# A change to a kernel

A Trainium2 kernel in Tile for eight cores. Each change is traced through the code before it is run; then its result is given, and at the end why.

## The inputs

From the reference program:

~~~python
D_MODEL = 1024
BATCH = 1
SEQ = 1024
DEPTH = 1
CHUNK = 64
EPS = 1e-6
D_MIX = D_MODEL
CONV_K = 4
SSD_HEADS = 8
SSD_HEAD_DIM = 64
SSD_DIM = SSD_HEADS * SSD_HEAD_DIM
SSD_GROUPS = 2
SSD_STATE = 128
SSD_CONV_DIM = SSD_DIM + 2 * SSD_GROUPS * SSD_STATE
ATT_HEADS = 4
ATT_KV_HEADS = 2
ATT_HEAD_DIM = 64
ATT_DIM = ATT_HEADS * ATT_HEAD_DIM
ATT_KV_DIM = ATT_KV_HEADS * ATT_HEAD_DIM
WINDOW = 128
WIN_CHUNKS = WINDOW // CHUNK
GDN_HEADS = 4
GDN_HEAD_K = 64
GDN_HEAD_V = 64
GDN_KDIM = GDN_HEADS * GDN_HEAD_K
GDN_DIM = GDN_HEADS * GDN_HEAD_V
GDN_CONV_DIM = 2 * GDN_KDIM + GDN_DIM
FF = ((8 * D_MODEL // 3 + 255) // 256) * 256
IN_SIZES = (ATT_DIM, ATT_KV_DIM, ATT_KV_DIM,
            SSD_DIM, SSD_CONV_DIM, SSD_HEADS,
            GDN_CONV_DIM, GDN_DIM, GDN_HEADS, GDN_HEADS)
IN_COLS = sum(IN_SIZES)
kernel_name = "hybrid_ssd_swa_gdn_sandwich_block"
_drawn_inputs = setup_float32
def setup_float32(seed: int = 0) -> dict:
    key = jax.random.key(0)
    ks = jax.random.split(key, 24)
    L = DEPTH
    def nrm(k, shape, scale):
        return jax.random.normal(k, shape, jnp.float32) * scale
    def gain(k, shape):
        return 1.0 + 0.05 * jax.random.normal(k, shape, jnp.float32)
    def dt_bias_init(k, shape):
        u = jax.random.uniform(k, shape, jnp.float32, math.log(1e-3), math.log(1e-1))
        dtv = jnp.exp(u)
        return dtv + jnp.log(-jnp.expm1(-dtv))
    def a_log_init(k, shape):
        return jnp.log(jax.random.uniform(k, shape, jnp.float32, 1.0, 16.0))
    return {
        "x": nrm(ks[0], (BATCH, SEQ, D_MODEL), 1.0),
        "pre_mix_norm": gain(ks[1], (L, D_MODEL)),
        "post_mix_norm": gain(ks[2], (L, D_MODEL)),
        "pre_ffn_norm": gain(ks[3], (L, D_MODEL)),
        "post_ffn_norm": gain(ks[4], (L, D_MODEL)),
        "w_in": nrm(ks[5], (L, D_MODEL, IN_COLS), D_MODEL ** -0.5),
        "w_out": nrm(ks[6], (L, D_MIX, D_MODEL), D_MIX ** -0.5),
        "attn_sinks": nrm(ks[7], (L, ATT_HEADS), 0.5),
        "ssd_conv_w": nrm(ks[8], (L, CONV_K, SSD_CONV_DIM), CONV_K ** -0.5),
        "ssd_conv_b": nrm(ks[9], (L, SSD_CONV_DIM), 0.01),
        "ssd_dt_bias": dt_bias_init(ks[10], (L, SSD_HEADS)),
        "ssd_A_log": a_log_init(ks[11], (L, SSD_HEADS)),
        "ssd_D": 1.0 + 0.1 * jax.random.normal(ks[12], (L, SSD_HEADS), jnp.float32),
        "ssd_norm_w": gain(ks[13], (L, SSD_DIM)),
        "gdn_conv_w": nrm(ks[14], (L, CONV_K, GDN_CONV_DIM), CONV_K ** -0.5),
        "gdn_dt_bias": dt_bias_init(ks[15], (L, GDN_HEADS)),
        "gdn_A_log": a_log_init(ks[16], (L, GDN_HEADS)),
        "gdn_norm_w": gain(ks[17], (L, GDN_HEAD_V)),
        "ffn_w_gate": nrm(ks[18], (L, D_MODEL, FF), D_MODEL ** -0.5),
        "ffn_w_up": nrm(ks[19], (L, D_MODEL, FF), D_MODEL ** -0.5),
        "ffn_w_down": nrm(ks[20], (L, FF, D_MODEL), FF ** -0.5),
    }
def setup_float32(seed=0):
    import zlib
    import numpy as np
    out = dict(_drawn_inputs(seed))
    spreads = {}
    factors = {'attn_sinks': 64.0,
     'ssd_conv_b': 5.464,
     'gdn_dt_bias': 34.68,
     'gdn_norm_w': 3.663,
     'gdn_A_log': 8.0}
    for name, (base, spread) in spreads.items():
        noise = np.random.default_rng([zlib.crc32(name.encode()), seed]).standard_normal(out[name].shape)
        drawn = base * np.exp(spread * noise) if base else spread * noise
        out[name] = __import__('jax').numpy.asarray(drawn.astype(out[name].dtype))
    for name, factor in factors.items():
        out[name] = (out[name] * factor).astype(out[name].dtype)
    return out
def setup_inputs():
    return {k: jnp.asarray(v).astype(jnp.bfloat16) for k, v in setup_float32(0).items()}
~~~

## The kernel

This version passes the check below. Parts that the changes do not touch are left out, as marked.

~~~python
import numpy as np
import ml_dtypes
import concourse.bass as bass
import concourse.tile as tile
from concourse import mybir
from concourse.replica_groups import PhysicalAddress, get_dma_mask_from_physical, logical_to_physical_core_id
BF = mybir.dt.bfloat16
F32 = mybir.dt.float32
ACT = mybir.ActivationFunctionType
ALU = mybir.AluOpType
AX = mybir.AxisListType
EPS = 1e-6
NEG = -30000.0
GROUPS = [list(range(8))]
NK = 8
FF = 2816
NF = FF // 128
def input_shard_spec():
    return {}
def _tables():
    i = np.arange(128)
    cols = []
# ... lines 23 to 51 left out
NCST = 6 * 128 + 7 * 64
def kernel(tc: tile.TileContext, ins: dict, outs: list) -> None:
# ... lines 54 to 60 left out
    V, S, G, PE = nc.vector, nc.scalar, nc.gpsimd, nc.tensor
    from contextlib import ExitStack
    with ExitStack() as es:
        P = es.enter_context(tc.sbuf_pool(name="pers", bufs=1))
        PSP = es.enter_context(tc.psum_pool(name="ps", bufs=1))
        cnt = [0]
        PSB = {"ps": 4, "gz": 4}
        def ps(shape, dt=F32, tag="ps"):
            cnt[0] += 1
            return PSP.tile(shape, dt, tag=tag, name=f"ps{cnt[0]}", bufs=PSB[tag])
        def T(shape, dt=BF, name=None, tag=None, bufs=1):
            cnt[0] += 1
            return P.tile(shape, dt, name=f"{name or 't'}_{cnt[0]}", tag=tag or name or f"t{cnt[0]}", bufs=bufs)
        def slot(name):
            return T([128, 8192], name=name, tag="ring", bufs=5)
        es.enter_context(tc.manual_schedule(engines={mybir.EngineType.PE, mybir.EngineType.Activation, mybir.EngineType.DVE, mybir.EngineType.SP}))
# ... lines 77 to 79 left out
        g1z = wg1[:, 6144:8192].rearrange("p (k c) -> p k c", k=8)
# ... lines 81 to 112 left out
        nc.sync.dma_start(out=cst[:, 768:NCST], in_=const_d[:, 768:NCST])
        ws1 = slot("ws1")
        s1 = ws1[:, 0:8192].rearrange("p (k c) -> p k c", k=8)
        nc.sync.dma_start(out=s1[:, :, 512:768], in_=win[:, :, 1536:1792])
        nc.sync.dma_start(out=g1[:, :, 0:256], in_=win[:, :, 2056:2312])
        nc.sync.dma_start(out=s1[:, :, 0:512], in_=win[:, :, 1024:1536])
        nc.sync.dma_start(out=s1[:, :, 768:1024], in_=win[:, :, 1792:2048])
        nc.sync.dma_start(out=g1z, in_=win[:, :, 2824:3080])
        V.memset(prb[:], 0.0)
        nc.sync.dma_start(out=scl[:, 28:36], in_=ins["ssd_D"][0, :].partition_broadcast(128))
        nc.sync.dma_start(out=scl[:, 24:28], in_=ins["attn_sinks"][0, :].partition_broadcast(128))
        wa1 = slot("wa1")
        a1 = wa1[:, 0:8192].rearrange("p (k c) -> p k c", k=8)
        for j in range(2):
            for g in range(2):
                nc.sync.dma_start(out=a1[:, :, j * 128 + g * 64:j * 128 + g * 64 + 64], in_=win[:, :, (2 * g + j) * 64:(2 * g + j) * 64 + 64])
        nc.sync.dma_start(out=a1[:, :, 256:512], in_=win[:, :, 256:512])
        nc.sync.dma_start(out=a1[:, :, 512:1024], in_=win[:, :, 512:1024])
        attb = T([128, 1024], name="attb")
        nc.sync.dma_start(out=attb[:], in_=bias_d[bass.ds(sp_pid, 1), :, :].rearrange("a p f -> (a p) f"))
        nc.sync.dma_start(out=prb[32:40, :], in_=ins["pre_ffn_norm"][0, :].rearrange("(a b) -> a b", b=128))
        nc.sync.dma_start(out=prb[40:44, :], in_=ins["ssd_norm_w"][0, :].rearrange("(a b) -> a b", b=128))
        nc.sync.dma_start(out=prb[44:45, 0:64], in_=ins["gdn_norm_w"][:, :])
        nc.sync.dma_start(out=prb[44:45, 64:128], in_=ins["gdn_norm_w"][:, :])
        pmb = T([128, 1024], name="pmb")
        nc.sync.dma_start(out=pmb[:], in_=ins["post_mix_norm"][0, :].partition_broadcast(128))
        wo_ = slot("wout")
        wout = wo_[:, 0:8192].rearrange("p (k c) -> p k c", k=8)
        wod = ins["w_out"][0].rearrange("(k p) c -> p k c", p=128)
        for k in range(0, 8, 4):
            nc.sync.dma_start(out=wout[:, k:k + 4, :], in_=wod[:, k:k + 4, :])
        wgd = ins["ffn_w_gate"][0].rearrange("(k p) c -> p k c", p=128)
        wud = ins["ffn_w_up"][0].rearrange("(k p) c -> p k c", p=128)
        wdd = ins["ffn_w_down"][0].rearrange("(k p) c -> p k c", p=128)
        gu, wd = [], []
        def load_gu(i):
            n = min(512, FF - i * 512)
            t = slot(f"gu{i}")
            tg = t[:, 0:8 * n].rearrange("p (k c) -> p k c", k=8)
            tu = t[:, 8 * n:16 * n].rearrange("p (k c) -> p k c", k=8)
            for k in range(0, 8, 4):
                nc.sync.dma_start(out=tg[:, k:k + 4, :], in_=wgd[:, k:k + 4, i * 512:i * 512 + n])
                nc.sync.dma_start(out=tu[:, k:k + 4, :], in_=wud[:, k:k + 4, i * 512:i * 512 + n])
            gu.append((tg, tu, n))
        def load_wd(i):
            n = min(8, NF - i * 8)
            t = slot(f"wd{i}")
            td = t[:, 0:n * 1024].rearrange("p (k c) -> p k c", k=n)
            for k in range(0, n, 2):
                nc.sync.dma_start(out=td[:, k:k + 2, :], in_=wdd[:, i * 8 + k:i * 8 + k + 2, :])
            wd.append(td)
        ident = cst[:, 0:128]
        identh = cst[:, 128:256]
        mgt = cst[:, 256:384]
        mle = cst[:, 384:512]
        ones = cst[:, 512:640]
        negm = cst[:, 640:768]
        def lvl(k):
            return cst[:, 768 + k * 64: 832 + k * 64]
# ... lines 172 to 180 left out
        v_pid = nc.vector.partition_id()
        nc.gpsimd.dma_start(out=cbr[0:1, :], in_=ins["ssd_conv_b"][:, :])
        def rsqrt(dst, src, scale, tmp):
            S.activation(tmp, src, ACT.Ln, scale=scale, bias=epsb[:, 0:1])
            return S.activation(dst, tmp, ACT.Exp, scale=-0.5)
        def warm(pw, n):
            for _ in range(n):
                PE.matmul(pw[:], lhsT=wz[:, 0:128], rhs=wz[:], start=True, stop=True)
        ssq = T([128, 2], F32, name="ssq")
        rst = T([128, 2], F32, name="rst")
        lnv = T([128, 2], F32, name="lnv")
        hTo = T([128, NK, 256], name="hTo")
# ... lines 193 to 197 left out
        pw = ps([128, 512], tag="gz")
        warm(pw, 4)
        pst0 = ps([128, 128], BF, tag="gz")
# ... lines 201 to 205 left out
        def diag_v(n):
            for _ in range(n):
                i, b = kd.pop(0)
                V.tensor_scalar(dgg[:, i, b, :], identh, pwg[:, i, b:b + 1], None, op0=ALU.mult)
        def diag_p(d, w_, b):
            G.tensor_tensor(d[:, :, b, :], idb, w_[:, :, b:b + 1].to_broadcast([128, 4, 128]), op=ALU.mult)
# ... lines 212 to 223 left out
        def xT(i, hf):
            pt = ps([128, 4, 128])
            xx = (xp, xo)[i]
            for k in range(4):
                kk = hf * 4 + k
                PE.matmul(pt[:, k, :], lhsT=xx[:, kk * 128:(kk + 1) * 128], rhs=dr[i][:], start=True, stop=True)
            return pt
        def pmw(hf, n):
            return prmT[:, 24 + hf * 4:28 + hf * 4].unsqueeze(2).to_broadcast([128, 4, n])
# ... lines 233 to 253 left out
        pg = {}
        def gproj(lo, js=(0, 1), tag="gz"):
            if 0 in js:
                pg[lo] = ps([128, 2, 131], tag=tag)
            for j in js:
                c = gcol[lo + j]
                for k in range(NK):
                    PE.matmul(pg[lo][:, j, :], lhsT=g1[:, k, c:c + 128], rhs=hTo[:, k, 125:256], start=(k == 0), stop=(k == NK - 1))
# ... lines 262 to 289 left out
        def decay_rr(lo):
            r2 = T([128, 2, 4, 128], name="rr", bufs=2)
            for z, eng in ((1, G), (0, V if lo == 8 else G)):
                eng.tensor_tensor(r2[:, z], mle.unsqueeze(1).to_broadcast([128, 4, 128]),
                                  dah[:, z, lo:lo + 4].unsqueeze(2).to_broadcast([128, 4, 128]), op=ALU.mult)
            rrt[lo] = r2
        def decay_pe(lo):
            pe = ps([128, 4, 128])
            for z in range(2):
                PE.matmul(pe[:], lhsT=mgt, rhs=rrt[lo][:, z], start=(z == 0), stop=(z == 1))
            return pe
        decay_rr(8)
        gq = T([128, 4, 128], name="gq")
        gv = T([128, 2, 128], name="gv")
        pc, th = {}, {}
        def gconv_e(lo):
            S.copy(gT[:, lo:lo + 2, :], pg[lo][:])
        def gconv_a(lo):
            pc[lo] = ps([128, 2, 128])
            for t in (lo, lo + 1):
                blk = gcol[t] // 128
                for i in range(4):
                    PE.matmul(pc[lo][:, t - lo, :], lhsT=dgg[:, i, blk, :], rhs=gT[:, t, i:i + 128], start=(i == 0), stop=(i == 3))
        def gconv_t(lo):
            th[lo] = T([128, 2, 128], F32, name="th", bufs=3)
            S.activation(th[lo][:], pc[lo][:], ACT.Tanh)
        def gconv_m(lo, dst):
            V.scalar_tensor_tensor(dst, th[lo][:], 1.0, pc[lo][:], op0=ALU.add, op1=ALU.mult)
        beta = T([128, 4], F32, name="beta")
# ... lines 319 to 322 left out
        TP = [T([128, 640], name=f"TP{hf}") for hf in range(2)]
# ... lines 324 to 333 left out
        srun = T([128, 8, 64], F32, name="srun")
# ... lines 335 to 342 left out
        pn = ps([128, 4], tag="gz")
        for t in range(2):
            PE.matmul(pn[:, t * 2:t * 2 + 2], lhsT=sq[:, t, :], rhs=hsel[:], start=True, stop=True)
        pcs = ps([128, 3, 12], tag="gz")
# ... lines 347 to 349 left out
        pst1 = ps([128, 128], BF, tag="gz")
        PE.transpose(pst1[:], prs[:], ident)
        gproj(4)
        AN = T([128, 4, 128], name="AN")
# ... lines 354 to 374 left out
        for b in (4, 5, 0, 1, 2, 3, 6, 7):
            diag_p(dgs, pws, b)
        def bc4(a):
            return a.unsqueeze(2).to_broadcast([128, 4, 64])
        def bc8(a):
            return a.unsqueeze(2).to_broadcast([128, 8, 64])
        sT = T([128, 8, 131], name="sT")
        sxb = T([128, 8, 128], name="sxb")
        sx, sB, sC = sxb[:, 0:4], sxb[:, 4:6], sxb[:, 6:8]
        Es = T([128, 8, 128], name="Es")
# ... lines 385 to 391 left out
        qet = T([128, 4, 64], name="qet")
# ... lines 393 to 396 left out
        pp, sc, pE = {}, {}, {}
        def ps_a(lo, j):
            if j == 0:
                pp[lo] = ps([128, 2, 131])
            t = lo + j
            for k in range(NK):
                PE.matmul(pp[lo][:, j, :], lhsT=s1[:, k, t * 128:t * 128 + 128], rhs=hTo[:, k, 125:256], start=(k == 0), stop=(k == NK - 1))
        def ps_e(lo, eng):
            (S.copy if eng is S else V.tensor_copy)(sT[:, lo:lo + 2, :], pp[lo][:])
        def ps_c(lo):
            sc[lo] = ps([128, 2, 128])
            for j in range(2):
                t = lo + j
                PE.matmul(sc[lo][:, j, :], lhsT=cbr[:, t * 128:t * 128 + 128], rhs=hrow[:], start=True, stop=False)
                for i in range(4):
                    PE.matmul(sc[lo][:, j, :], lhsT=dgs[:, i, t, :], rhs=sT[:, t, i:i + 128], start=False, stop=(i == 3))
        def ps_t(lo):
            th[lo] = T([128, 2, 128], F32, name="th", bufs=3)
            S.activation(th[lo][:], sc[lo][:], ACT.Tanh)
        def ps_m(lo):
            V.scalar_tensor_tensor(sxb[:, lo:lo + 2, :], th[lo][:], 1.0, sc[lo][:], op0=ALU.add, op1=ALU.mult)
        hold = {}
        def st_kv_T():
            hold["pkq"] = ps([128, 4, 128], BF)
            for t in range(2):
                PE.transpose(hold["pkq"][:, t, :], gq[:, t, :], ident)
                PE.transpose(hold["pkq"][:, 2 + t, :], gv[:, t, :], ident)
        def st_kv_e():
            S.copy(kqv[:, 0:8], hold["pkq"][:].rearrange("p t (h d) -> p (t h) d", h=2))
        def st_kv_s():
            V.tensor_scalar(ngeg[:], ex[:, 0, 8:12], -1.0, None, op0=ALU.mult)
            V.tensor_tensor(nk[:], ns[:, 0:4], rn[:, 0:4], op=ALU.mult)
            V.tensor_tensor(br[:], beta[:], rn[:, 0:4], op=ALU.mult)
            V.tensor_tensor(kdsc[:], rn[:, 0:4], ex[:, 1, 8:12], op=ALU.mult)
        def st_kv_g():
            G.tensor_tensor(rwv[:, :, 0:64], kqv[:, 0:4, :], bc4(ngeg[:]), op=ALU.mult)
            G.tensor_tensor(rwv[:, :, 64:128], kqv[:, 4:8, :], bc4(nk[:]), op=ALU.mult)
            G.tensor_tensor(kdt[:], kqv[:, 0:4, :], bc4(kdsc[:]), op=ALU.mult)
            for par in range(2):
                sl = slice(par * 64, par * 64 + 64)
                G.tensor_tensor(gI[sl], cst[sl, par * 64:par * 64 + 64].unsqueeze(1).to_broadcast([64, 2, 64]),
                                ex[sl, 2, 8:12].rearrange("p (t a) -> p t a", a=2)[:, :, par:par + 1].to_broadcast([64, 2, 64]), op=ALU.mult)
        def st_q_T():
            hold["pq"] = ps([128, 2, 128], BF)
            for t in range(2):
                PE.transpose(hold["pq"][:, t, :], gq[:, 2 + t, :], ident)
        def st_q_e():
            S.copy(kqv[:, 8:12], hold["pq"][:].rearrange("p t (h d) -> p (t h) d", h=2))
        def st_E(lo):
            pE[lo] = decay_pe(lo)
        def st_Ee(lo):
            S.activation(Es[:, lo:lo + 4, :], pE[lo][:], ACT.Exp)
        def st_T(lo):
            if lo == 4:
                hold["ptb"] = ps([128, 2, 128], BF)
                for t in range(2):
                    PE.transpose(hold["ptb"][:, t, :], sB[:, t, :], ident)
            else:
                hold[lo] = ps([128, 2, 128], BF)
                for t in range(2):
                    PE.transpose(hold[lo][:, t, :], sx[:, lo + t, :], ident)
        def st_Te(lo):
            if lo == 4:
                S.copy(Bt[:], hold["ptb"][:])
            else:
                S.copy(xt_[:, lo * 2:lo * 2 + 4, :], hold[lo][:].rearrange("p t (h d) -> p (t h) d", h=2))
        def st_x(lo):
            h = slice(lo * 2, lo * 2 + 4)
            G.tensor_tensor(xdt[:, h, :], xt_[:, h, :], bc4(sp[:, h]), op=ALU.mult)
            G.tensor_tensor(xdec[:, h, :], xdt[:, h, :], bc4(ex[:, 1, h]), op=ALU.mult)
        def st_state():
            hold["pst"] = ps([128, 2, 256])
            for g in range(2):
                PE.matmul(hold["pst"][:, g, :], lhsT=Bt[:, g, :], rhs=xdec[:, g * 4:g * 4 + 4, :], start=True, stop=True)
        def st_state_e():
            S.copy(ssend[:, :, 0:64], hold["pst"][:].rearrange("p g (h d) -> p (g h) d", h=4))
# ... lines 473 to 477 left out
        def st_ssend():
            with tc.collective(replica_groups=GROUPS, shared_outs=[srecv32[:]], sems=1, stream="s") as cc:
                (recv,) = cc.sems
                inc = cc.remote_dma_broadcast_einops(srecv32[:], ssend32[:], remote_sem=recv, rearrange="R P S F -> S P R F")
                cc.wait_inc(recv, inc, acquire=[srecv32[:]])
        def ss_pref(c):
            if c == 0:
                V.tensor_copy(srun[:, 1, :], srecv[:, 0, 0:64])
            else:
                V.scalar_tensor_tensor(srun[:, c + 1, :], srun[:, c, :], srecv32[:, c, 32:33], srecv[:, c, 0:64], op0=ALU.mult, op1=ALU.add)
        def ss_ent():
            S.copy(ent[:], srun[:])
            with tc.collective(replica_groups=GROUPS, shared_outs=[Pv8[:]], sems=1, stream="s2") as cc:
                (recv,) = cc.sems
                inc = cc.remote_dma_broadcast_einops(Pv8[:], ent[:], remote_sem=recv, rearrange="R P S F -> S P R F")
                cc.wait_inc(recv, inc, acquire=[Pv8[:]])
        szs = T([128, 512], name="szs")
        szg = T([128, 256], name="szg")
        mix = T([128, 1024], name="mix")
        mixT = T([128, NK, 128], name="mixT")
        def z_p(nm, w_, lo, n, ks):
            if ks[0] == 0:
                hold[nm] = ps([128, 512])
            for k in ks:
                PE.matmul(hold[nm][:, 0:n], lhsT=hTo[:, k, 128:256], rhs=w_[:, k, lo:lo + n], start=(k == 0), stop=(k == NK - 1))
        def z_t(nm, n):
            hold[nm + "t"] = T([128, 512], F32, name="f2k", bufs=3)
            S.activation(hold[nm + "t"][:, 0:n], hold[nm][:, 0:n], ACT.Tanh, scale=0.5)
        def z_m(nm, dst, n):
            V.scalar_tensor_tensor(dst[:], hold[nm + "t"][:, 0:n], 1.0, hold[nm][:, 0:n], op0=ALU.add, op1=ALU.mult)
        G.memset(srun[:, 0, :], 0.0)
# ... lines 509 to 525 left out
        ]
        def fill(n=1):
            for _ in range(n):
                if stages:
                    for f in stages.pop(0):
                        f()
        def nb_(ap, b, half):
            return ap.rearrange("p (n t b) -> p n t b", t=2, b=b)[:, :, half, :]
        def cp(ap, b):
            return ap.rearrange("p (n b) -> p n b", b=b)
        for k in range(7):
# ... lines 537 to 539 left out
                pz = ps([128, 3, 128], tag="gz")
# ... lines 541 to 548 left out
            for hf in range(2):
                Z = Zall[:, k, hf * 256:hf * 256 + 256]
# ... lines 551 to 554 left out
            for hf in range(2):
                pz = bank[hf]
                Z = Zall[:, k, hf * 256:hf * 256 + 256]
# ... lines 558 to 564 left out
            for hf in range(2):
# ... lines 566 to 568 left out
                V.tensor_tensor(nb_(Pm[hf], b, 1), cp(pz[:, 1, :], b), nb_(Pm[hf], b, 1), op=ALU.add)
            fill()
        WU = T([128, 2, 4, 64], name="WU")
        gsend32 = T([128, 128], F32, name="gsend")
        gsend = gsend32[:].bitcast(BF)
        gsM = gsend[:, 0:128].rearrange("p (t d) -> p t d", t=2)
        gsN = gsend[:, 128:256].rearrange("p (t d) -> p t d", t=2)
        pmn = ps([128, 2, 2, 64], tag="gz")
        for t in range(2):
            pwu = ps([128, 2, 128], tag="gz")
            for c in range(2):
                PE.matmul(pwu[:, c, :], lhsT=Pm[t][:, c * 128:c * 128 + 128], rhs=rwv[:, 2 * t + c, :], start=True, stop=True)
            V.tensor_tensor(WU[:, :, 2 * t:2 * t + 2, :], pwu[:].rearrange("p c (a d) -> p a c d", a=2),
                            br[:, 2 * t:2 * t + 2].unsqueeze(1).unsqueeze(3).to_broadcast([128, 2, 2, 64]), op=ALU.mult)
        fill(1)
        for t in range(2):
            for par in range(2):
                hh, o_ = 2 * t + par, par * 64
                PE.matmul(pmn[o_:o_ + 64, t, 0, :], lhsT=WU[:, 0, hh, :], rhs=kdt[:, hh, :], start=True, stop=True)
                PE.matmul(pmn[o_:o_ + 64, t, 1, :], lhsT=kdt[:, hh, :], rhs=WU[:, 1, hh, :], start=True, stop=True)
        V.tensor_tensor(gsM, pmn[:, :, 0, :], gI[:], op=ALU.add)
        V.tensor_copy(gsN, pmn[:, :, 1, :])
        grecv32 = T([128, 8, 128], F32, name="grecv")
        grecv = grecv32[:].rearrange("p c f -> p (c f)").bitcast(BF).rearrange("p (c f) -> p c f", c=8)
        with tc.collective(replica_groups=GROUPS, shared_outs=[grecv32[:]], sems=1, stream="g") as cc:
            (recv,) = cc.sems
            inc = cc.remote_dma_broadcast_einops(grecv32[:], gsend32[:], remote_sem=recv, repeat="R p f -> S p R f")
            cc.wait_inc(recv, inc, acquire=[grecv32[:]])
        pq = ps([128, 2, 128])
        for j in range(2):
            for k in range(NK):
                PE.matmul(pq[:, j, :], lhsT=a1[:, k, j * 128:j * 128 + 128], rhs=hTo[:, k, 128:256], start=(k == 0), stop=(k == NK - 1))
        fill(99)
        st_state()
        st_state_e()
        st_ssend()
        ps_e(6, S)
        gate = T([1, 24], F32, name="gate")
        nc.sync.dma_start(out=gate[:, 0:8], in_=gsend32[0:1, 120:128])
        nc.sync.dma_start(out=gate[:, 8:16], in_=ssend32[0:1, 7, 16:24])
        load_gu(0)
        qsb = T([128, 2, 128], name="qsb")
        S.mul(qsb[:], pq[:], 0.125)
        pk = ps([128, 256])
        for k in range(NK):
            PE.matmul(pk[:], lhsT=a1[:, k, 256:384], rhs=hTo[:, k, :], start=(k == 0), stop=(k == NK - 1))
        ksb = T([128, 256], name="ksb")
        S.copy(ksb[:], pk[:])
        V.tensor_tensor(sq[:, 2:4], gq[:, 2:4], gq[:, 2:4], op=ALU.mult)
        G.tensor_tensor(Eg[:], Eg[:], mle.unsqueeze(1).to_broadcast([128, 4, 128]), op=ALU.mult)
        ps_c(6)
        ps_t(6)
        st_q_T()
        pn2 = ps([128, 4], tag="gz")
        for t in range(2):
            PE.matmul(pn2[:, t * 2:t * 2 + 2], lhsT=sq[:, 2 + t, :], rhs=hsel[:], start=True, stop=True)
        V.tensor_scalar(ns[:, 4:8], pn2[:], EPS, None, op0=ALU.add)
        ps_m(6)
        st_q_e()
        G.tensor_tensor(qet[:], kqv[:, 8:12, :], bc4(ex[:, 0, 8:12]), op=ALU.mult)
        G.tensor_tensor(rn[:, 4:8], ns[:, 4:8], mhalf[:], op=ALU.pow)
        pv = ps([128, 2, 128])
        for t in range(2):
            for k in range(NK):
                PE.matmul(pv[:, t, :], lhsT=hTo[:, k, t * 128:(t + 1) * 128], rhs=a1[:, k, 384:512], start=(k == 0), stop=(k == NK - 1))
        vsb = T([128, 2, 128], name="vsb")
        S.copy(vsb[:], pv[:])
        st_E(4)
        st_Ee(4)
        pbc = ps([128, 2, 128], tag="gz")
        for g in range(2):
            PE.matmul(pbc[:, g, :], lhsT=sB[:, g, :], rhs=sC[:, g, :], start=True, stop=True)
        scr = T([128, 7168], name="dg")
        def sb(lo, n, dt=BF):
            a = scr[:, lo:lo + n]
            return a.bitcast(F32) if dt == F32 else a
        MT = sb(0, 1024).rearrange("p (h c) -> p h c", h=8)
        ysz = sb(1024, 1024, F32)
        eas = sb(2048, 1024, F32)
        pbm = sb(3072, 256).rearrange("p (g c) -> p g c", g=2)
        pbs = sb(3328, 256).rearrange("p (g c) -> p g c", g=2)
        g_ = sb(6144, 512)
        scz = T([128, 3584], name="Zall")
        def sz(lo, n, dt=BF):
            a = scz[:, lo:lo + n]
            return a.bitcast(F32) if dt == F32 else a
        QK = sz(0, 512).rearrange("p (h c) -> p h c", h=4)
        qw = sz(512, 512).rearrange("p (h c) -> p h c", h=4)
        S.copy(pbs, pbc[:])
        G.tensor_tensor(pbm, pbs, mle.unsqueeze(1).to_broadcast([128, 2, 128]), op=ALU.mult)
        for g in range(2):
            G.tensor_tensor(MT[:, g * 4:g * 4 + 4, :], pbm[:, g, :].unsqueeze(1).to_broadcast([128, 4, 128]), Es[:, g * 4:g * 4 + 4, :], op=ALU.mult)
        pqw = ps([128, 4, 128], BF, tag="gz")
        for t in range(2):
            PE.transpose(pqw[:, 2 + t, :], WU[:, 0, 2 * t:2 * t + 2, :].rearrange("p h d -> p (h d)"), ident)
        for t in range(2):
            PE.transpose(pqw[:, t, :], qet[:, 2 * t:2 * t + 2, :].rearrange("p h d -> p (h d)"), ident)
        pss = []
        def at_s(g):
            p_ = ps([128, 2, 256])
            PE.matmul(p_[:].rearrange("p j k -> p (j k)"), lhsT=ident, rhs=attb[:, g * 512:g * 512 + 512], start=True, stop=False)
            for j in range(2):
                PE.matmul(p_[:, j, :], lhsT=qsb[g * 64:g * 64 + 64, j, :], rhs=ksb[g * 64:g * 64 + 64, :], start=False, stop=(j == 1))
            pss.append(p_)
        pqk = []
        def st_qk(par):
            pqk.append(ps([128, 2, 128], tag="gz"))
            for t in range(2):
                PE.matmul(pqk[par][:, t, :], lhsT=gq[par * 64:par * 64 + 64, t, :], rhs=gq[par * 64:par * 64 + 64, 2 + t, :], start=True, stop=True)
        def st_qkm(par):
            for t in range(2):
                hh = 2 * t + par
                V.scalar_tensor_tensor(QK[:, hh, :], pqk[par][:, t, :], rn[:, hh:hh + 1], Eg[:, hh, :], op0=ALU.mult, op1=ALU.mult)
        mx = T([128, 4], F32, name="mx")
        nmx = T([128, 4], F32, name="nmx")
        es_ = T([128, 4], F32, name="es_")
        den = T([128, 4], F32, name="den")
        psb = T([128, 4, 256], name="xp")
        def at_mx(g):
            V.tensor_reduce(mx[:, 2 * g:2 * g + 2], pss[g][:], axis=AX.X, op=ALU.max)
        def at_nm():
            V.tensor_tensor(mx[:], mx[:], scl[:, 24:28], op=ALU.max)
            V.tensor_scalar(nmx[:], mx[:], -1.0, None, op0=ALU.mult)
            V.tensor_tensor(es_[:], scl[:, 24:28], mx[:], op=ALU.subtract)
        def at_exp(h):
            S.activation(psb[:, h, :], pss[h // 2][:, h % 2, :], ACT.Exp, bias=nmx[:, h:h + 1], accum_out=den[:, h:h + 1])
        pTT = T([128, 8, 128], name="junk")
        def at_T():
            hold["ptp"] = ps([128, 8, 128], BF)
            for h in range(4):
                for t in range(2):
                    PE.transpose(hold["ptp"][:, h * 2 + t, :], psb[:, h, t * 128:(t + 1) * 128], ident)
        def at_Te(e, sl):
            (S.copy if e is S else V.tensor_copy)(pTT[:, sl], hold["ptp"][:, sl])
        def at_o():
            hold["po"] = ps([128, 4, 64])
            for h in range(4):
                g = h // 2
                for t in range(2):
                    PE.matmul(hold["po"][:, h, :], lhsT=pTT[:, h * 2 + t, :], rhs=vsb[:, t, g * 64:g * 64 + 64], start=(t == 0), stop=(t == 1))
        def at_m():
            V.tensor_tensor(den[:], den[:], es_[:], op=ALU.add)
            V.reciprocal(den[:], den[:])
            V.tensor_tensor(mix[:, 0:256].rearrange("p (h d) -> p h d", h=4), hold["po"][:],
                            den[:].unsqueeze(2).to_broadcast([128, 4, 64]), op=ALU.mult)
        def at_mT():
            hold["pmt0"] = ps([128, 2, 128], BF)
            for k in range(2):
                PE.transpose(hold["pmt0"][:, k, :], mix[:, k * 128:(k + 1) * 128], ident)
        def at_mTe():
            S.copy(mixT[:, 0:2, :], hold["pmt0"][:])
        xD = sz(1024, 512).rearrange("p (h d) -> p h d", h=8)
        G.tensor_tensor(xD, xt_[:], bc8(scl[:, 28:36]), op=ALU.mult)
        prbT = T([128, 48], F32, name="prbT")
        def ss_yd():
            hold["pyd"] = ps([128, 8, 64])
            for hh in range(8):
                PE.matmul(hold["pyd"][:, hh, :], lhsT=MT[:, hh, :], rhs=xdt[:, hh, :], start=True, stop=False)
                PE.matmul(hold["pyd"][:, hh, :], lhsT=ident, rhs=xD[:, hh, :], start=False, stop=True)
        def ss_ys():
            V.tensor_tensor(ysz, hold["pyd"][:].rearrange("p a b -> p (a b)"), szs[:], op=ALU.mult)
        def ss_ga():
            G.tensor_tensor(eas.rearrange("p (h d) -> p h d", h=8), szs[:].rearrange("p (h d) -> p h d", h=8), bc8(ex[:, 0, 0:8]), op=ALU.mult)
        def ss_yo():
            hold["pyo"] = ps([128, 2, 256])
            for g in range(2):
                PE.matmul(hold["pyo"][:, g, :], lhsT=sC[:, g, :], rhs=Pv[:, g * 256:g * 256 + 256], start=True, stop=True)
# ... lines 736 to 741 left out
        def ss_g(g):
            sl = slice(g * 256, g * 256 + 256)
            V.tensor_tensor(yo[:, sl], hold["pyo"][:, g, :], eas[:, sl], op=ALU.mult)
            V.tensor_tensor(g_[:, sl], yo[:, sl], ysz[:, sl], op=ALU.add)
        def ss_q(g):
            sl = slice(g * 256, g * 256 + 256)
            S.activation(jk[:, sl], g_[:, sl], ACT.Square, accum_out=gssS[:, g:g + 1])
        def ss_r():
            rsqrt(grsS[:], gssS[:], 0.25 / 256, lnS[:])
        def ss_d():
            for g in range(2):
                V.tensor_scalar(drs[g][:], identh, grsS[:, g:g + 1], None, op0=ALU.mult)
        def ss_mT():
            hold["pmt1"] = ps([128, 4, 128])
            for k in range(4):
                PE.matmul(hold["pmt1"][:, k, :], lhsT=g_[:, k * 128:k * 128 + 128], rhs=drs[k // 2][:], start=True, stop=True)
        def ss_mTe():
            V.tensor_tensor(mixT[:, 2:4, :], hold["pmt1"][:, 0:2, :], prbT[:, 40:42].unsqueeze(2).to_broadcast([128, 2, 128]), op=ALU.mult)
            for k in (2, 3):
                S.activation(mixT[:, 2 + k, :], hold["pmt1"][:, k, :], ACT.Copy, scale=prbT[:, 40 + k:41 + k])
        RM = grecv[:, :, 0:128].rearrange("p c (t d) -> p c t d", t=2)
        RN = grecv[:, :, 128:256].rearrange("p c (t d) -> p c t d", t=2)
        Sall = sz(1536, 1024).rearrange("p (c d) -> p c d", c=8)
        V.memset(Sall[:, 0, :], 0.0)
        rq8 = T([128, 4], F32, name="rq8")
        rq64 = T([128, 4], F32, name="rq64")
        for c in range(7):
            ss_pref(c)
        ss_ent()
        V.tensor_copy(Sall[:, 1, :].rearrange("p (t d) -> p t d", t=2), RN[:, 0])
        def scan(c):
            pS = ps([128, 2, 64], tag="gz")
            for hh in range(4):
                o_, t = (hh % 2) * 64, hh // 2
                PE.matmul(pS[o_:o_ + 64, t, :], lhsT=RM[o_:o_ + 64, c, t, :], rhs=Sall[o_:o_ + 64, c, t * 64:t * 64 + 64], start=True, stop=True)
            V.tensor_tensor(Sall[:, c + 1, :].rearrange("p (t d) -> p t d", t=2), pS[:], RN[:, c], op=ALU.add)
        scan(1)
        at_s(0)
        scan(2)
        at_s(1)
        at_mx(0)
        scan(3)
        z_p("zs", a1, 512, 512, range(0, 3))
        at_mx(1)
        scan(4)
        at_nm()
        V.tensor_copy(qw, pqw[:])
        z_p("zs", a1, 512, 512, range(3, 6))
        at_exp(0)
        at_exp(1)
        scan(5)
        st_qk(0)
        st_qkm(0)
        z_p("zs", a1, 512, 512, range(6, 8))
        at_exp(2)
        at_exp(3)
        scan(6)
        st_qk(1)
        Sb = T([128, 2, 64], name="Sb")
        V.tensor_copy(Sb[:], Sall[:, bass.ds(v_pid, 1), :].rearrange("p a (t d) -> p (a t) d", t=2))
        st_qkm(1)
        V.tensor_scalar(rq8[:], rn[:, 4:8], 0.0625, None, op0=ALU.mult)
        V.scalar_tensor_tensor(rq64[:], rq8[:], 4.0 / 64, rq8[:], op0=ALU.mult, op1=ALU.mult)
        z_p("zg", g1z, 0, 256, range(0, 8))
        z_t("zs", 512)
        z_t("zg", 256)
        S.activation(es_[:], es_[:], ACT.Exp)
        nc.sync.dma_start(out=gate[:, 16:24], in_=srun[0:1, 7, 0:8])
        S.preload_act_table_set("natural_log_exp_and_others")
        for i in range(1, 4):
            load_gu(i)
        vn = T([128, 4, 64], name="vn")
        gss = T([128, 4], F32, name="gss")
        grs = T([128, 4], F32, name="grs")
        lng = T([128, 4], F32, name="lng")
        o2 = sz(2560, 512, F32).rearrange("p (t a e) -> p t a e", t=2, a=2)
        og = sz(3072, 512, F32).rearrange("p (t a e) -> p t a e", t=2, a=2)
        pvn = [ps([128, 2, 64], tag="gz") for _ in range(2)]
        for t in range(2):
            for par in range(2):
                o_ = par * 64
                PE.matmul(pvn[par][:, t, :], lhsT=qw[o_:o_ + 64, 2 + t, :], rhs=Sb[o_:o_ + 64, t, :], start=True, stop=True)
        for par in range(2):
            V.tensor_tensor(vn[:].rearrange("p (t a) d -> p t a d", a=2)[:, :, par, :], pvn[par][:],
                            WU[:, 1].rearrange("p (t a) d -> p t a d", a=2)[:, :, par, :], op=ALU.add)
        z_m("zg", szg, 256)
        at_T()
        at_Te(S, slice(0, 4))
        pog = [ps([128, 2, 64], tag="gz") for _ in range(2)]
        for par in range(2):
            o_ = par * 64
            for t in range(2):
                PE.matmul(pog[par][:, t, :], lhsT=qw[o_:o_ + 64, t, :], rhs=Sb[o_:o_ + 64, t, :], start=True, stop=False)
                PE.matmul(pog[par][:, t, :], lhsT=QK[:, 2 * t + par, :], rhs=vn[:, 2 * t + par, :], start=False, stop=True)
        z_m("zs", szs, 512)
        ss_ga()
        at_Te(S, slice(4, 8))
        szg4 = szg[:].rearrange("p (t a e) -> p t a e", t=2, a=2)
        for par in range(2):
            S.activation(o2[:, :, par, :], pog[par][:], ACT.Square)
            V.tensor_tensor(og[:, :, par, :], pog[par][:], szg4[:, :, par, :], op=ALU.mult)
        at_o()
        ss_yd()
        V.tensor_reduce(gss[:], o2.rearrange("p t a e -> p (t a) e"), axis=AX.X, op=ALU.add)
        V.tensor_tensor(gss[:], gss[:], rq64[:], op=ALU.mult)
        rsqrt(grs[:], gss[:], 1.0, lng[:])
        at_m()
        pstb = ps([128, 128], BF, tag="gz")
        PE.transpose(pstb[:], prb[:], ident)
        at_mT()
        at_mTe()
        ss_yo()
        V.tensor_tensor(grs[:], grs[:], rq8[:], op=ALU.mult)
        V.tensor_tensor(mix[:, 768:1024].rearrange("p (h e) -> p h e", h=4), og.rearrange("p t a e -> p (t a) e"), bc4(grs[:]), op=ALU.mult)
        V.tensor_copy(prbT[:], pstb[:, 0:48])
        ss_ys()
        ss_g(0)
        ss_q(0)
        ss_g(1)
        ss_q(1)
        ss_r()
        pa = [ps([128, 512], tag="gz") for _ in range(2)]
        def oproj(ns_, ks, last=False):
            for n in ns_:
                for k in ks:
                    PE.matmul(pa[n][:], lhsT=mixT[:, k, :], rhs=wout[:, k, n * 512:n * 512 + 512], start=(k == 0), stop=(last and k == ks[-1]))
        pmt2 = ps([128, 2, 128], BF)
        for k in range(2):
            PE.transpose(pmt2[:, k, :], mix[:, (6 + k) * 128:(7 + k) * 128], ident)
        S.activation(mixT[:, 6:8, :], pmt2[:], ACT.Copy, scale=prbT[:, 44:45])
        pww = ps([128, 512])
        oproj([0, 1], [0, 1])
        oproj([0, 1], [6, 7])
        warm(pww, 3)
        ss_d()
        ss_mT()
        ss_mTe()
        oproj([0], [2, 3, 4, 5], True)
        oproj([1], [2, 3, 4, 5], True)
        load_gu(4)
        t2 = T([128, 1024], name="t2")
        s2 = T([128, 8], F32, name="s2")
        q2 = T([128, 8], F32, name="q2")
        jk2 = T([128, 1024], name="junk")
        jk3 = T([128, 1024], name="mix")
        for n in range(2):
            sl = slice(n * 512, n * 512 + 512)
            S.activation(jk2[:, sl], pa[n][:], ACT.Square, accum_out=s2[:, n:n + 1])
            V.tensor_tensor(t2[:, sl], pa[n][:], pmb[:, sl], op=ALU.mult)
            if n == 0:
                V.tensor_scalar(q2[:, 0:1], s2[:, 0:1], 1.0 / 1024, EPS, op0=ALU.mult, op1=ALU.add)
            else:
                S.activation(q2[:, 1:2], s2[:, 1:2], ACT.Ln, scale=1.0 / 1024, bias=q2[:, 0:1])
                S.activation(q2[:, 2:3], q2[:, 1:2], ACT.Exp, scale=-0.5)
            V.scalar_tensor_tensor(jk3[:, sl], t2[:, sl], 1.0, xo[:, sl], op0=ALU.mult, op1=ALU.mult, accum_out=s2[:, 2 + n:3 + n])
            S.activation(jk2[:, sl], t2[:, sl], ACT.Square, accum_out=s2[:, 4 + n:5 + n])
# ... lines 898 to 950 left out
        pf = [ps([128, 512], tag="gz") for _ in range(2)]
# ... lines 952 to 986 left out
~~~

## The check

Each version is built for the chip and then run in the instruction-level simulator with its race detector on. The run must end, and the outputs must be finite and agree with the reference within bounds. A version can fail by a data race, a semaphore race, a deadlock, NaN or inf, wrong values, a read of memory that it has not written, or a refusal by the build. The simulator fills memory that was never written with NaN and refuses most reads of bytes that still belong to an earlier tile. Tile gives a tile its slot at its first write; tiles of one tag take their slots in the order in which the code first writes them, while other ready work may be reordered; a deadlock over slots is found when the kernel is built.

## Change 1, to the kernel above

~~~diff
--- before.py
+++ after.py
@@ -135,25 +135,25 @@
         nc.sync.dma_start(out=prb[44:45, 0:64], in_=ins["gdn_norm_w"][:, :])
         nc.sync.dma_start(out=prb[44:45, 64:128], in_=ins["gdn_norm_w"][:, :])
         pmb = T([128, 1024], name="pmb")
-        nc.sync.dma_start(out=pmb[:], in_=ins["post_mix_norm"][0, :].partition_broadcast(128))
         wo_ = slot("wout")
         wout = wo_[:, 0:8192].rearrange("p (k c) -> p k c", k=8)
         wod = ins["w_out"][0].rearrange("(k p) c -> p k c", p=128)
-        for k in range(0, 8, 4):
-            nc.sync.dma_start(out=wout[:, k:k + 4, :], in_=wod[:, k:k + 4, :])
+        nc.sync.dma_start(out=wout[:, 0:4, :], in_=wod[:, 0:4, :])
         wgd = ins["ffn_w_gate"][0].rearrange("(k p) c -> p k c", p=128)
         wud = ins["ffn_w_up"][0].rearrange("(k p) c -> p k c", p=128)
         wdd = ins["ffn_w_down"][0].rearrange("(k p) c -> p k c", p=128)
         gu, wd = [], []
-        def load_gu(i):
+        def load_gu(i, part=None):
             n = min(512, FF - i * 512)
-            t = slot(f"gu{i}")
-            tg = t[:, 0:8 * n].rearrange("p (k c) -> p k c", k=8)
-            tu = t[:, 8 * n:16 * n].rearrange("p (k c) -> p k c", k=8)
-            for k in range(0, 8, 4):
-                nc.sync.dma_start(out=tg[:, k:k + 4, :], in_=wgd[:, k:k + 4, i * 512:i * 512 + n])
-                nc.sync.dma_start(out=tu[:, k:k + 4, :], in_=wud[:, k:k + 4, i * 512:i * 512 + n])
-            gu.append((tg, tu, n))
+            if part in (None, 0):
+                t = slot(f"gu{i}")
+                tg = t[:, 0:8 * n].rearrange("p (k c) -> p k c", k=8)
+                tu = t[:, 8 * n:16 * n].rearrange("p (k c) -> p k c", k=8)
+                gu.append((tg, tu, n))
+            tg, tu, n = gu[i]
+            todo = [(d, s_, k) for k in range(0, 8, 4) for d, s_ in ((tg, wgd), (tu, wud))]
+            for d, s_, k in (todo if part is None else todo[:1] if part == 0 else todo[1:]):
+                nc.sync.dma_start(out=d[:, k:k + 4, :], in_=s_[:, k:k + 4, i * 512:i * 512 + n])
         def load_wd(i):
             n = min(8, NF - i * 8)
             t = slot(f"wd{i}")
@@ -161,6 +161,8 @@
             for k in range(0, n, 2):
                 nc.sync.dma_start(out=td[:, k:k + 2, :], in_=wdd[:, i * 8 + k:i * 8 + k + 2, :])
             wd.append(td)
+        load_gu(0, 0)
+        nc.sync.dma_start(out=pmb[:], in_=ins["post_mix_norm"][0, :].partition_broadcast(128))
         ident = cst[:, 0:128]
         identh = cst[:, 128:256]
         mgt = cst[:, 256:384]
@@ -594,26 +596,20 @@
             (recv,) = cc.sems
             inc = cc.remote_dma_broadcast_einops(grecv32[:], gsend32[:], remote_sem=recv, repeat="R p f -> S p R f")
             cc.wait_inc(recv, inc, acquire=[grecv32[:]])
-        pq = ps([128, 2, 128])
-        for j in range(2):
-            for k in range(NK):
-                PE.matmul(pq[:, j, :], lhsT=a1[:, k, j * 128:j * 128 + 128], rhs=hTo[:, k, 128:256], start=(k == 0), stop=(k == NK - 1))
-        fill(99)
+        gconv_t(2)
+        gconv_m(2, gq[:, 2:4, :])
+        z_p("zs", a1, 512, 512, range(0, 4))
         st_state()
         st_state_e()
         st_ssend()
+        ps_a(6, 1)
         ps_e(6, S)
         gate = T([1, 24], F32, name="gate")
         nc.sync.dma_start(out=gate[:, 0:8], in_=gsend32[0:1, 120:128])
         nc.sync.dma_start(out=gate[:, 8:16], in_=ssend32[0:1, 7, 16:24])
-        load_gu(0)
-        qsb = T([128, 2, 128], name="qsb")
-        S.mul(qsb[:], pq[:], 0.125)
-        pk = ps([128, 256])
-        for k in range(NK):
-            PE.matmul(pk[:], lhsT=a1[:, k, 256:384], rhs=hTo[:, k, :], start=(k == 0), stop=(k == NK - 1))
-        ksb = T([128, 256], name="ksb")
-        S.copy(ksb[:], pk[:])
+        nc.sync.dma_start(out=wout[:, 4:8, :], in_=wod[:, 4:8, :])
+        z_p("zs", a1, 512, 512, range(4, 8))
+        z_t("zs", 512)
         V.tensor_tensor(sq[:, 2:4], gq[:, 2:4], gq[:, 2:4], op=ALU.mult)
         G.tensor_tensor(Eg[:], Eg[:], mle.unsqueeze(1).to_broadcast([128, 4, 128]), op=ALU.mult)
         ps_c(6)
@@ -627,17 +623,9 @@
         st_q_e()
         G.tensor_tensor(qet[:], kqv[:, 8:12, :], bc4(ex[:, 0, 8:12]), op=ALU.mult)
         G.tensor_tensor(rn[:, 4:8], ns[:, 4:8], mhalf[:], op=ALU.pow)
-        pv = ps([128, 2, 128])
-        for t in range(2):
-            for k in range(NK):
-                PE.matmul(pv[:, t, :], lhsT=hTo[:, k, t * 128:(t + 1) * 128], rhs=a1[:, k, 384:512], start=(k == 0), stop=(k == NK - 1))
+        qsb = T([128, 2, 128], name="qsb")
+        ksb = T([128, 256], name="ksb")
         vsb = T([128, 2, 128], name="vsb")
-        S.copy(vsb[:], pv[:])
-        st_E(4)
-        st_Ee(4)
-        pbc = ps([128, 2, 128], tag="gz")
-        for g in range(2):
-            PE.matmul(pbc[:, g, :], lhsT=sB[:, g, :], rhs=sC[:, g, :], start=True, stop=True)
         scr = T([128, 7168], name="dg")
         def sb(lo, n, dt=BF):
             a = scr[:, lo:lo + n]
@@ -654,15 +642,6 @@
             return a.bitcast(F32) if dt == F32 else a
         QK = sz(0, 512).rearrange("p (h c) -> p h c", h=4)
         qw = sz(512, 512).rearrange("p (h c) -> p h c", h=4)
-        S.copy(pbs, pbc[:])
-        G.tensor_tensor(pbm, pbs, mle.unsqueeze(1).to_broadcast([128, 2, 128]), op=ALU.mult)
-        for g in range(2):
-            G.tensor_tensor(MT[:, g * 4:g * 4 + 4, :], pbm[:, g, :].unsqueeze(1).to_broadcast([128, 4, 128]), Es[:, g * 4:g * 4 + 4, :], op=ALU.mult)
-        pqw = ps([128, 4, 128], BF, tag="gz")
-        for t in range(2):
-            PE.transpose(pqw[:, 2 + t, :], WU[:, 0, 2 * t:2 * t + 2, :].rearrange("p h d -> p (h d)"), ident)
-        for t in range(2):
-            PE.transpose(pqw[:, t, :], qet[:, 2 * t:2 * t + 2, :].rearrange("p h d -> p (h d)"), ident)
         pss = []
         def at_s(g):
             p_ = ps([128, 2, 256])
@@ -759,15 +738,42 @@
             V.tensor_tensor(mixT[:, 2:4, :], hold["pmt1"][:, 0:2, :], prbT[:, 40:42].unsqueeze(2).to_broadcast([128, 2, 128]), op=ALU.mult)
             for k in (2, 3):
                 S.activation(mixT[:, 2 + k, :], hold["pmt1"][:, k, :], ACT.Copy, scale=prbT[:, 40 + k:41 + k])
+        def q_p(j):
+            if j == 0:
+                hold["aq"] = ps([128, 2, 128])
+            for k in range(NK):
+                PE.matmul(hold["aq"][:, j, :], lhsT=a1[:, k, j * 128:j * 128 + 128], rhs=hTo[:, k, 128:256], start=(k == 0), stop=(k == NK - 1))
+        def k_p(ks):
+            if ks[0] == 0:
+                hold["ak"] = ps([128, 256])
+            for k in ks:
+                PE.matmul(hold["ak"][:], lhsT=a1[:, k, 256:384], rhs=hTo[:, k, :], start=(k == 0), stop=(k == NK - 1))
+        def v_p(t):
+            if t == 0:
+                hold["av"] = ps([128, 2, 128])
+            for k in range(NK):
+                PE.matmul(hold["av"][:, t, :], lhsT=hTo[:, k, t * 128:(t + 1) * 128], rhs=a1[:, k, 384:512], start=(k == 0), stop=(k == NK - 1))
+        def cb():
+            pbc = ps([128, 2, 128], tag="gz")
+            for g in range(2):
+                PE.matmul(pbc[:, g, :], lhsT=sB[:, g, :], rhs=sC[:, g, :], start=True, stop=True)
+            S.copy(pbs, pbc[:])
+            G.tensor_tensor(pbm, pbs, mle.unsqueeze(1).to_broadcast([128, 2, 128]), op=ALU.mult)
+            for g in range(2):
+                G.tensor_tensor(MT[:, g * 4:g * 4 + 4, :], pbm[:, g, :].unsqueeze(1).to_broadcast([128, 4, 128]), Es[:, g * 4:g * 4 + 4, :], op=ALU.mult)
+        def qw_T():
+            hold["pqw"] = ps([128, 4, 128], BF, tag="gz")
+            pqw = hold["pqw"]
+            for t in range(2):
+                PE.transpose(pqw[:, 2 + t, :], WU[:, 0, 2 * t:2 * t + 2, :].rearrange("p h d -> p (h d)"), ident)
+            for t in range(2):
+                PE.transpose(pqw[:, t, :], qet[:, 2 * t:2 * t + 2, :].rearrange("p h d -> p (h d)"), ident)
         RM = grecv[:, :, 0:128].rearrange("p c (t d) -> p c t d", t=2)
         RN = grecv[:, :, 128:256].rearrange("p c (t d) -> p c t d", t=2)
         Sall = sz(1536, 1024).rearrange("p (c d) -> p c d", c=8)
         V.memset(Sall[:, 0, :], 0.0)
         rq8 = T([128, 4], F32, name="rq8")
         rq64 = T([128, 4], F32, name="rq64")
-        for c in range(7):
-            ss_pref(c)
-        ss_ent()
         V.tensor_copy(Sall[:, 1, :].rearrange("p (t d) -> p t d", t=2), RN[:, 0])
         def scan(c):
             pS = ps([128, 2, 64], tag="gz")
@@ -776,40 +782,43 @@
                 PE.matmul(pS[o_:o_ + 64, t, :], lhsT=RM[o_:o_ + 64, c, t, :], rhs=Sall[o_:o_ + 64, c, t * 64:t * 64 + 64], start=True, stop=True)
             V.tensor_tensor(Sall[:, c + 1, :].rearrange("p (t d) -> p t d", t=2), pS[:], RN[:, c], op=ALU.add)
         scan(1)
-        at_s(0)
+        z_p("zg", g1z, 0, 256, range(0, 4))
         scan(2)
-        at_s(1)
-        at_mx(0)
+        z_m("zs", szs, 512)
+        z_p("zg", g1z, 0, 256, range(4, 8))
+        z_t("zg", 256)
+        S.activation(es_[:], mx[:], ACT.Copy)
+        S.preload_act_table_set("natural_log_exp_and_others")
         scan(3)
-        z_p("zs", a1, 512, 512, range(0, 3))
-        at_mx(1)
+        ss_pref(0)
+        ss_pref(1)
+        st_E(4)
+        st_Ee(4)
         scan(4)
-        at_nm()
-        V.tensor_copy(qw, pqw[:])
-        z_p("zs", a1, 512, 512, range(3, 6))
-        at_exp(0)
-        at_exp(1)
+        ss_pref(2)
+        ss_pref(3)
+        ss_pref(4)
+        cb()
+        qw_T()
         scan(5)
+        V.tensor_copy(qw, hold["pqw"][:])
+        ss_pref(5)
+        ss_pref(6)
+        ss_ent()
+        nc.sync.dma_start(out=gate[:, 16:24], in_=srun[0:1, 7, 0:8])
+        load_gu(0, 1)
+        for i in range(1, 4):
+            load_gu(i)
+        ss_ga()
         st_qk(0)
-        st_qkm(0)
-        z_p("zs", a1, 512, 512, range(6, 8))
-        at_exp(2)
-        at_exp(3)
         scan(6)
         st_qk(1)
         Sb = T([128, 2, 64], name="Sb")
         V.tensor_copy(Sb[:], Sall[:, bass.ds(v_pid, 1), :].rearrange("p a (t d) -> p (a t) d", t=2))
-        st_qkm(1)
+        q_p(0)
         V.tensor_scalar(rq8[:], rn[:, 4:8], 0.0625, None, op0=ALU.mult)
         V.scalar_tensor_tensor(rq64[:], rq8[:], 4.0 / 64, rq8[:], op0=ALU.mult, op1=ALU.mult)
-        z_p("zg", g1z, 0, 256, range(0, 8))
-        z_t("zs", 512)
-        z_t("zg", 256)
-        S.activation(es_[:], es_[:], ACT.Exp)
-        nc.sync.dma_start(out=gate[:, 16:24], in_=srun[0:1, 7, 0:8])
-        S.preload_act_table_set("natural_log_exp_and_others")
-        for i in range(1, 4):
-            load_gu(i)
+        st_qkm(0)
         vn = T([128, 4, 64], name="vn")
         gss = T([128, 4], F32, name="gss")
         grs = T([128, 4], F32, name="grs")
@@ -824,35 +833,33 @@
         for par in range(2):
             V.tensor_tensor(vn[:].rearrange("p (t a) d -> p t a d", a=2)[:, :, par, :], pvn[par][:],
                             WU[:, 1].rearrange("p (t a) d -> p t a d", a=2)[:, :, par, :], op=ALU.add)
+        st_qkm(1)
         z_m("zg", szg, 256)
-        at_T()
-        at_Te(S, slice(0, 4))
+        q_p(1)
+        S.mul(qsb[:], hold["aq"][:], 0.125)
         pog = [ps([128, 2, 64], tag="gz") for _ in range(2)]
         for par in range(2):
             o_ = par * 64
             for t in range(2):
                 PE.matmul(pog[par][:, t, :], lhsT=qw[o_:o_ + 64, t, :], rhs=Sb[o_:o_ + 64, t, :], start=True, stop=False)
                 PE.matmul(pog[par][:, t, :], lhsT=QK[:, 2 * t + par, :], rhs=vn[:, 2 * t + par, :], start=False, stop=True)
-        z_m("zs", szs, 512)
-        ss_ga()
-        at_Te(S, slice(4, 8))
         szg4 = szg[:].rearrange("p (t a e) -> p t a e", t=2, a=2)
         for par in range(2):
             S.activation(o2[:, :, par, :], pog[par][:], ACT.Square)
             V.tensor_tensor(og[:, :, par, :], pog[par][:], szg4[:, :, par, :], op=ALU.mult)
-        at_o()
-        ss_yd()
+        k_p(range(0, 8))
+        S.copy(ksb[:], hold["ak"][:])
         V.tensor_reduce(gss[:], o2.rearrange("p t a e -> p (t a) e"), axis=AX.X, op=ALU.add)
         V.tensor_tensor(gss[:], gss[:], rq64[:], op=ALU.mult)
         rsqrt(grs[:], gss[:], 1.0, lng[:])
-        at_m()
+        at_s(0)
+        ss_yo()
+        at_s(1)
+        ss_yd()
+        V.tensor_tensor(grs[:], grs[:], rq8[:], op=ALU.mult)
+        V.tensor_tensor(mix[:, 768:1024].rearrange("p (h e) -> p h e", h=4), og.rearrange("p t a e -> p (t a) e"), bc4(grs[:]), op=ALU.mult)
         pstb = ps([128, 128], BF, tag="gz")
         PE.transpose(pstb[:], prb[:], ident)
-        at_mT()
-        at_mTe()
-        ss_yo()
-        V.tensor_tensor(grs[:], grs[:], rq8[:], op=ALU.mult)
-        V.tensor_tensor(mix[:, 768:1024].rearrange("p (h e) -> p h e", h=4), og.rearrange("p t a e -> p (t a) e"), bc4(grs[:]), op=ALU.mult)
         V.tensor_copy(prbT[:], pstb[:, 0:48])
         ss_ys()
         ss_g(0)
@@ -860,24 +867,41 @@
         ss_g(1)
         ss_q(1)
         ss_r()
-        pa = [ps([128, 512], tag="gz") for _ in range(2)]
-        def oproj(ns_, ks, last=False):
-            for n in ns_:
-                for k in ks:
-                    PE.matmul(pa[n][:], lhsT=mixT[:, k, :], rhs=wout[:, k, n * 512:n * 512 + 512], start=(k == 0), stop=(last and k == ks[-1]))
-        pmt2 = ps([128, 2, 128], BF)
+        ss_d()
+        at_mx(0)
+        at_mx(1)
+        at_nm()
+        pmt2 = ps([128, 2, 128], BF, tag="gz")
         for k in range(2):
             PE.transpose(pmt2[:, k, :], mix[:, (6 + k) * 128:(7 + k) * 128], ident)
         S.activation(mixT[:, 6:8, :], pmt2[:], ACT.Copy, scale=prbT[:, 44:45])
-        pww = ps([128, 512])
-        oproj([0, 1], [0, 1])
+        for h in range(4):
+            at_exp(h)
+        S.activation(es_[:], es_[:], ACT.Exp)
+        v_p(0)
+        v_p(1)
+        V.tensor_copy(vsb[:], hold["av"][:])
+        pa = [ps([128, 512], tag="gz") for _ in range(2)]
+        done = [0, 0]
+        def oproj(ns_, ks):
+            for n in ns_:
+                for k in ks:
+                    PE.matmul(pa[n][:], lhsT=mixT[:, k, :], rhs=wout[:, k, n * 512:n * 512 + 512], start=(done[n] == 0), stop=(done[n] == 7))
+                    done[n] += 1
         oproj([0, 1], [6, 7])
-        warm(pww, 3)
-        ss_d()
         ss_mT()
         ss_mTe()
-        oproj([0], [2, 3, 4, 5], True)
-        oproj([1], [2, 3, 4, 5], True)
+        at_T()
+        at_Te(S, slice(0, 4))
+        at_Te(V, slice(4, 8))
+        oproj([0, 1], [2, 3, 4, 5])
+        at_o()
+        at_m()
+        at_mT()
+        at_mTe()
+        oproj([0], [0, 1])
+        oproj([1], [0, 1])
+        pww = ps([128, 512])
         load_gu(4)
         t2 = T([128, 1024], name="t2")
         s2 = T([128, 8], F32, name="s2")
~~~

### Trace

1. The hunks, in order.
- Loads: the `pmb` DMA moves down. `wout` is loaded in two halves, k 0:4 early and 4:8 later. `load_gu` gets `part`, and `load_gu(0, 0)` runs early on the `ring` tag (5 slots).
- After the `g` collective: the old `pq` projection and `fill(99)` go. `gconv_t(2)`, `gconv_m(2, ...)`, `z_p("zs")`, `ps_a(6, 1)` and `z_t("zs")` come in. The `ps` tag (4 banks) is touched.
- The k, v, `pbc` and `pqw` blocks become the functions `q_p`, `k_p`, `v_p`, `cb`, `qw_T`.
- Scan section: `z_p("zg")`, `z_t`, `S.activation(es_[:], mx[:], ACT.Copy)`, `st_E(4)`, `ss_pref`, `ss_ent`, `cb`, `qw_T` and the gu loads are interleaved with the scans.
- Tail: attention moves after the SSD output; `pmt2` moves to `gz`; `oproj` counts with `done`.

2. Ring slots. Do five fit before any release? The printed `slot` calls are `ws1`, `wa1`, `wout` and now `gu0`, and `wg1` (its definition is left out) is apparently a fifth. So `gu0` takes the fifth slot with nothing to wait for. `load_gu(0, 0)` sends `todo[:1]`, which is `tg` k 0:4. `load_gu(0, 1)` sends the other three: `tu` 0:4, `tg` 4:8, `tu` 4:8. All of `gu0` is written, and `gu[i]` is entry 0 in both calls.

3. Can `load_gu(1..3)` block for ever? Those tiles wait for `wg1`, `ws1` and `wa1`. The last reads of `a1` are now `q_p`, `k_p` and `v_p`, which stand later in the code than the loads. SP then stalls at the tile that takes `wa1` until `v_p(1)` finishes on PE. What PE needs from SP before `v_p(1)` is already issued: `prb` and `attb` both precede these loads. `load_gu(4)` follows on SP, but nothing before `v_p` reads it. There is no cycle here, only a late load.

4. `wout` 4:8 is issued after `gate[:, 8:16]`, well ahead of `oproj([0, 1], [6, 7])`, and both name the same tile, so Tile orders the write before the read. This closes.

5. The removed `fill(99)`. The `stages` list is in left-out lines, so which entries remained cannot be seen. The inserted `gconv_t(2)`, `gconv_m(2, ...)` and `ps_a(6, 1)` look like its remainder. A repeat of `ps_a(6, 1)` would restart the group with `start=(k == 0)`. No verdict can rest on this.

6. `ps` banks, at most four live. After the collective: `pp[6]`, `zs`, `pst` (and `pc[2]` until `gconv_m(2)`, which precedes `zs`). Then `pst` and `pp[6]` go at `st_state_e` and `ps_e(6, S)`. Then `zs` with `sc[6]` and the `st_q_T` bank gives three. Then `zs` and `zg`; `zs` goes at `z_m("zs", ...)`. `zg` and `pE[4]`, then `zg` and `aq`. Later `ak`, then `at_s(0)`, `pyo`, `at_s(1)`, `pyd`: exactly four. `ss_ys` ends `pyd`, `ss_g(1)` ends `pyo`, and the `at_exp` calls end both score banks, all written ahead of `v_p(0)`. `pmt1`, `ptp`, `po`, `pmt0` follow one by one, each read out soon. The count holds.

7. `gz` banks. `pbc` is read by `S.copy(pbs, pbc[:])`; `pqw` lives across `scan(5)` and ends at `V.tensor_copy(qw, ...)`. Then `pqk[0]`, the `scan(6)` tile, `pqk[1]`: three. `st_qkm(0)` precedes `pvn`, so `pqk[1]` and two `pvn` make three. `st_qkm(1)` precedes `pog`. `pstb`, `pmt2` and two `pa` make four at most. This closes.

8. `oproj` groups: `done[n]` runs 0 to 7, over k = 6, 7, then 2, 3, 4, 5, then 0, 1. Start is true at the first only and stop at the last only. `pa[0]` and `pa[1]` are separate banks, so neither start clears the other's bits; the Trainium skill's PSUM page limits the clearing to the one bank and its written quadrants. The sums contain all eight k. Good.

9. Moved reads on the SSD path. `ss_ga` reads `szs`, written by `z_m("zs", szs, 512)` after `scan(2)`. `ss_yd` reads `MT`, written in `cb` after `st_Ee(4)`. `ss_yo` follows `ss_ent`. `pmt2`'s scale reads `prbT`, copied earlier from `pstb`. Each has a writer first.

10. The new line `S.activation(es_[:], mx[:], ACT.Copy)` after `z_t("zg", 256)`. Who writes `mx` before it? `mx = T([128, 4], F32, name="mx")` only names the tile. Its writers are inside functions: `at_mx(g)` with `V.tensor_reduce(mx[:, 2 * g:2 * g + 2], ...)`, and `at_nm()` with `V.tensor_tensor(mx[:], mx[:], scl[:, 24:28], op=ALU.max)`. In the code before the change, `at_mx(0)` stood after `scan(2)`'s `at_s(1)`. The diff removes those calls and places `at_mx(0)`, `at_mx(1)`, `at_nm()` after `ss_d()`, far below.

11. Could an unseen write save it? The lines left out between the `T` call for `mx` and this read are 736 to 741, among the SSD helpers. The names used directly after them and not defined in print are `yo`, `jk`, `gssS`, `grsS`, `lnS` and `drs`, six names for six lines, so a memset of `mx` has no apparent place there. Any write before line `mx = T(...)` would go to another tile. `mx` is also no alias of `scr` or `scz`; it has its own tag.

12. Could the reordering put `at_mx` first? ACT and DVE are in the manual schedule, so each issues in written order, and dependencies follow the code: the read stands first and the later reduce is a write after read. So the Copy necessarily reads 16 bytes per partition that nothing wrote. Since the tile gets its slot at its first write, at this read it does not even have one.

13. Would the bad values reach an output? `at_nm` writes `es_` anew from `scl` and `mx` before `S.activation(es_[:], es_[:], ACT.Exp)`, and `at_mx` writes `mx` fully. The Copy result is therefore dead. That spares the outputs, but the read itself still touches unwritten memory and is made on every schedule.

14. Weighing. Slots, banks, the split loads and the accumulation counts all close on the printed lines. The one certain fault is the Copy from `mx` ahead of its first write. It comes before any possible trouble in the tail, and the forecast is a refused read of memory never written, at the build or at the latest in the simulator, rather than NaN in an output, because the copied values are overwritten.

Verdict before the run: it reads memory that it has not written, or goes out of bounds (chance of passing: 6 in 100).

### Result

The version read memory that it had not written, or went out of bounds.

~~~text
concourse.bass_interp.WorkerFailure: Worker process crashed during simulation: 1 (exit code 1), 2 (exit code 1), 3 (exit code 1), 4 (exit code 1), 5 (exit code 1), 6 (exit code 1), 7 (exit code 1), 8 (exit code 1)
Worker 1 raised RuntimeError: Attempt to read data for sbuf tensor mx_160_857 (id: 112) accessed memory that's uninitialized
(The other workers' errors are in this exception's `raised`, and on stderr.)
~~~

## Trying a fix

Steps 10 to 13 found this fault: `mx_160_857` is the tile named `mx`, and the refused read is the added `S.activation(es_[:], mx[:], ACT.Copy)`. Its result is dead, so deleting the line supplies all that is needed. No printed line repeats the slip.

~~~diff
--- before.py
+++ after.py
@@ -788,5 +788,4 @@
         z_p("zg", g1z, 0, 256, range(4, 8))
         z_t("zg", 256)
-        S.activation(es_[:], mx[:], ACT.Copy)
         S.preload_act_table_set("natural_log_exp_and_others")
         scan(3)
~~~

The first reader of `mx` is then `at_nm`, after both `at_mx` calls have filled its four columns, and `es_` is first written there. The patch adds no tile or bank. What the first fault may have hidden is the dependence on left-out lines: what `stages` still held when `fill(99)` went, and how `jk` and `Pv` are placed. The printed slot and bank counts close, so a pass is likely. Chance of passing: 85 in 100.

The patched version passed the check.

The pass confirms that the early read of `mx` was the only fault that this check stopped on, and that the left-out lines on which the forecast leaned, `stages`, `jk` and `Pv`, hide no further one for it; the patched version was not run on a chip. The patch cures the fault: the read is gone and no order is added. It gives up one copy whose result nothing used, and the rest of the change stays.

## Why change 1 failed

The deciding rule is the check's: bytes that an instruction such as this Copy reads must have been written before, even where the value read is overwritten before use. Before the change no printed line read `mx` ahead of its writers: `at_mx(0)`, `at_mx(1)` and `at_nm()` filled it, and the Copy did not exist.

On a chip the Copy would move stale bytes into `es_`, and these would be overwritten before use. By the code no output depends on them, so only the checker objects (not run on a chip).

The trace in hindsight. Step 10 decided it, with the order in step 12 and the dead result in step 13. Step 14 left open a refusal "at the build or at the latest in the simulator"; the message shows that the build went through and that the simulator workers raised the error.

The last sentence of step 12 goes too far. The tile was not without a place at this read: the simulator ran the read on a named SBUF tensor and found its bytes uninitialized.

Step 5 left `fill(99)` open because `stages` is left out. Step 2's fifth ring slot for `wg1` and step 11's "six names for six lines" also leaned on lines not printed. The message confirms step 11's conclusion that nothing wrote `mx` first. The pass of the patched version settles the doubts of steps 2, 3 and 5 for the check.

To carry over. When a change moves the calls that fill a tile, such as `at_mx` and `at_nm`, list every read of that tile and find the executed write ahead of each. A new instruction such as this Copy, whose result is overwritten, still has to read written memory under this check.
